# A change to a kernel

A Trainium2 kernel in Tile. Each change is traced through the code before it is run; then its result is given, and at the end why.

## The inputs

From the reference program:

~~~python
D_MODEL = 1024
BATCH = 1
SEQ = 256
DEPTH = 1
MIX_WIDTH = D_MODEL
POOL_WIDTH = MIX_WIDTH // 2
POOL_WINDOWS = (2, 4, 8, 16)
N_POOL_GROUPS = len(POOL_WINDOWS)
POOL_GROUP_DIM = POOL_WIDTH // N_POOL_GROUPS
ATTN_WIDTH = MIX_WIDTH - POOL_WIDTH
HEAD_DIM = 64
N_ATTN_HEADS = ATTN_WIDTH // HEAD_DIM
DILATED_BRANCHES = ((128, 1), (512, 4), (2048, 16))
ATTN_BLOCK = 128
IN_WIDTH = POOL_WIDTH + 3 * ATTN_WIDTH
N_REL_BUCKETS = 32
REL_MAX_EXACT = N_REL_BUCKETS // 2
REL_MAX_DISTANCE = 2048
N_EXPERTS = 32
TOP_K = 4
D_EXPERT = D_MODEL
SWIGLU_LIMIT = 7.0
SWIGLU_ALPHA = 1.702
MOE_BLOCK = 128
PLE_DIM = 256
NORM_EPS = 1e-6
NEG_INF = -1e30
DEPTH_2 = 2
EPS = 1e-6
ROPE_THETA = 10000.0
NEG_INF_2 = -1e30
D_FF = 2816
N_BRANCH = 3
MIX_WIDTH_2 = 512
MLA_HEADS = 8
MLA_Q_RANK = 256
MLA_KV_RANK = 128
MLA_NOPE = 64
MLA_ROPE = 32
MLA_V = 64
MLA_QK = MLA_NOPE + MLA_ROPE
ATTN_BLOCK_Q = 128
GDN_HEADS = 4
GDN_DK = 128
GDN_DV = 128
GDN_CONV = 4
GDN_CHUNK = 64
MOBA_HEADS = 8
def setup_inputs(seed=0):
    out = dict(first_inputs(seed))
    for name, value in second_inputs(seed + 1).items():
        if name != "x":
            out[name + "_2"] = value
    return out
def setup_inputs(seed=0):
    import zlib
    import numpy as np
    out = dict(_drawn_inputs(seed))
    spreads = {}
    factors = {'b_gate_up': 8.0,
     'b_down': 8.0,
     'g_ple': 5.631,
     'ffa_norm_2': 4.241,
     'mix_norm_2': 3.331,
     'mla_cq_norm_2': 8.0,
     'mla_ckv_norm_2': 8.0,
     'mla_q_norm_2': 8.0,
     'mla_k_norm_2': 8.0,
     'gdn_out_norm_2': 7.176,
     'moba_q_norm_2': 8.0,
     'moba_k_norm_2': 8.0,
     'ffb_norm_2': 5.158}
    for name, (base, spread) in spreads.items():
        noise = np.random.default_rng([zlib.crc32(name.encode()), seed]).standard_normal(out[name].shape)
        drawn = base * np.exp(spread * noise) if base else spread * noise
        out[name] = jnp.asarray(drawn.astype(out[name].dtype))
    for name, factor in factors.items():
        out[name] = (out[name] * factor).astype(out[name].dtype)
    return out
~~~

## The kernel

This version passes the check below. Parts that the changes do not touch are left out, as marked.

~~~python
import math
from contextlib import ExitStack, contextmanager
import numpy as np
import concourse.bass as bass
import concourse.tile as tile
from concourse import mybir
F32 = mybir.dt.float32
F32R = mybir.dt.float32r
BF = mybir.dt.bfloat16
I32 = mybir.dt.int32
U32 = mybir.dt.uint32
U8 = mybir.dt.uint8
AF = mybir.ActivationFunctionType
OP = mybir.AluOpType
AX = mybir.AxisListType
PSUM = bass.MemoryType.PSUM
DRAM = bass.MemoryType.DRAM
P = 128
S = 256
D = 1024
KD = D // P
E = 32
CAP = 64
T4 = 12
EPS = 1e-6
BIG = 1e30
DFF = 2816
SLOTS = 16
WARM = 14
BANKS = {"mm": 4, "at": 2, "gd": 2}
LEVELS = (1, 2, 4, 8, 16, 32, 64)
def consts():
    i = np.arange(P)
    r, c = i[:, None], i[None, :]
    parts = {
        "ident": np.eye(P),
        "upper": r <= c,
        "before": r < c,
        "ones": np.ones((P, P)),
        "mask_t": np.where(c < r, -BIG, 0.0),
        "causal": np.where(c > r, -BIG, 0.0),
        "iota64": np.broadcast_to(np.arange(CAP), (P, CAP)),
        "iota32": np.broadcast_to(np.arange(E), (P, E)),
    }
    for name, half in (("mla", 16), ("moba", 32)):
        pos = np.arange(S, dtype=np.float32)
        freq = np.float32(10000.0) ** (-np.arange(half, dtype=np.float32) * np.float32(2.0) / np.float32(2 * half))
        ang = pos[:, None] * freq[None, :].astype(np.float32)
        for fn, t in (("cos", np.cos(ang)), ("sin", np.sin(ang))):
# ... lines 50 to 52 left out
    off, at = {}, 0
# ... lines 54 to 58 left out
    t = np.arange(S)
    for g, w in enumerate((2, 4, 8, 16)):
        cnt = np.minimum(t + 1, w).astype(np.float32)
        m = (t[:, None] <= t[None, :]) & (t[:, None] > t[None, :] - w)
# ... lines 63 to 79 left out
CONST, OFF = consts()
GAINS = [("g_mix", "g_mix", 0, KD), ("pool_scale", "pool_scale", 0, 4), ("g_ffn", "g_ffn", 0, KD), ("g_ple", "g_ple", 0, KD),
         ("g_final", "g_final", None, KD)]
for _l in range(2):
    GAINS += [((n, _l), n + "_2", _l, w) for n, w in (("ffa_norm", KD), ("mix_norm", KD), ("ffb_norm", KD), ("mla_cq_norm", 2),
                                                     ("mla_ckv_norm", 1), ("gdn_out_norm", 1))]
GAINS += [("conv", "gdn_conv_2", None, 96)]
def layout(a):
    gains = np.concatenate([(a[n] if l is None else a[n][l]).reshape(-1, P) for _, n, l, _ in GAINS]).T
    turned = lambda v: v.T.reshape(-1, P, S).transpose(1, 0, 2).reshape(P, -1)
    bgu = a["b_gate_up"][0].reshape(E, 4, 512).transpose(1, 0, 2).reshape(4 * E, 512)
    out = {"l_gains": gains, "l_x": turned(a["x"][0]), "l_p": turned(a["p"][0, 0]), "l_bgu": bgu}
    return {k: np.ascontiguousarray(v) for k, v in out.items()}
class Net:
    def __init__(self, tc, a):
        self.tc, self.nc, self.a = tc, tc.nc, a
    def setup(self, ctx):
        nc, a = self.nc, self.a
        self.dram = ctx.enter_context(self.tc.tile_pool(name="dram", bufs=1, space=DRAM))
        self.keep = ctx.enter_context(self.tc.tile_pool(name="keep", bufs=1))
        self.x2 = self.keep.tile([P, 2, D], F32, name="x2")
        self.ps = ctx.enter_context(self.tc.tile_pool(name="ps", bufs=1, space=PSUM))
        self.ring = ctx.enter_context(self.tc.tile_pool(name="ring", bufs=3))
        k = self.keep
        self.zero = k.tile([P, 512], BF, name="zero")
        nc.gpsimd.memset(self.zero, 0.0)
        self.ready(AF.Exp)
        b = self.bank("gd")
        for _ in range(WARM):
            nc.tensor.matmul(b, self.zero[:, :P], self.zero, start=True, stop=True)
        self.cm = k.tile([P, CONST["c_main"].shape[1]], F32, name="cm")
        self.c = {n: self.cm[:, o:o + w] for n, (o, w) in OFF.items()}
        self.ident = self.c["ident"]
        cols = k.tile([P, sum(g[-1] for g in GAINS)], F32, name="cols")
        nc.scalar.dma_start(cols, a["l_gains"])
        nc.scalar.dma_start(self.cm[:, :P], a["c_main"][:, :P])
        self.cols, at = {}, 0
        for key, _, _, n in GAINS:
# ... lines 118 to 120 left out
    def ready(self, f):
        t = self.keep.tile([P, 1], F32, name="ready", tag="ready", bufs=2)
        self.nc.scalar.activation(t, self.zero[:, :1], f)
    def slot(self, dt=F32):
        return self.big.tile([P, 2048], dt, name="slot", tag="slot")
    def bank(self, kind="at"):
        return self.ps.tile([P, 512], F32, name="bank_" + kind, tag=kind, bufs=BANKS[kind])
    def gain(self, name):
        return lambda b: self.cols[name][:, b:b + 1]
    def consts2(self):
        nc, k = self.nc, self.keep
        self.cols["first_ffa"] = k.tile([P, KD], F32, name="first_ffa")
        nc.vector.tensor_mul(self.cols["first_ffa"], self.cols["g_final"], self.cols["ffa_norm", 0])
        for n, c in (("identb", "ident"), ("causb", "causal"), ("maskb", "mask_t")):
            t = k.tile([P, P], BF, name=n)
            nc.vector.tensor_copy(t, self.c[c])
            setattr(self, n, t)
    def rsqrt(self, pool, v, n, name):
        nc = self.nc
        s = pool.tile([P, n], I32, name=name + "_s", tag=f"rs_s{n}", bufs=2)
        nc.vector.tensor_scalar(s, v.bitcast(I32), 1, None, op0=OP.logical_shift_right)
        y = pool.tile([P, n], F32, name=name + "_y", tag=f"rs_y{n}", bufs=4)
        nc.vector.tensor_scalar(y.bitcast(I32), s, -1.0, float(0x5F3759DF), op0=OP.mult, op1=OP.add)
        t = pool.tile([P, n], F32, name=name + "_t", tag=f"rs_t{n}", bufs=2)
        for _ in range(3):
# ... lines 146 to 150 left out
    def rstd(self, pool, x, name, keep=None):
        return self.rms(pool, self.squares(pool, x, name), name, keep)
    def squares(self, pool, x, name):
        nc = self.nc
        ss = pool.tile([P, 2], F32, name=name + "_ss", tag="ss", bufs=2)
        for t in range(2):
            junk = pool.tile([P, D], F32, name=name + "_j", tag="junk", bufs=1)
            nc.scalar.activation(junk, x[:, t, :], AF.Square, accum_out=ss[:, t:t + 1])
        return ss
    def rms(self, pool, ss, name, keep=None):
        nc = self.nc
        v = pool.tile([P, 2], F32, name=name + "_v", tag="ssv", bufs=2)
        nc.vector.tensor_scalar(v, ss, 1.0 / D, EPS, op0=OP.mult, op1=OP.add)
        return self.rsqrt(keep or pool, v, 2, name)
    def row_bcast(self, bank, cols, n):
        nc = self.nc
        nc.tensor.matmul(bank, cols.to_broadcast([P, P]), self.ident, start=True, stop=True)
    def chunk(self, src, kk, n, between=()):
        nc = self.nc
        src = src if isinstance(src, list) else [src]
        step = min(kk, max(1, 2048 // n))
        half = max(1, 1024 // n)
        out = []
        for k0 in range(0, kk, step):
            m = min(step, kk - k0)
            st = self.ring.tile([P, 2048], F32, name="st", tag="st")
            v = st[:, :m * n].rearrange("p (k f) -> p k f", f=n)
            at = 0
            for ap in src:
                w = half if between else m
                for k1 in range(0, m, w):
                    i = nc.sync.dma_start(v[:, k1:k1 + w, at:at + ap.shape[1]],
                                          ap[(k0 + k1) * P:(k0 + k1 + w) * P, :].rearrange("(k p) f -> p k f", p=P))
                    self.loads.append(i)
                    if between:
                        between.pop(0)()
                at += ap.shape[1]
            for k1 in range(0, m, half):
                hm = min(half, m - k1)
                if self.wsp is None:
                    wh = self.slot(F32R)
                    wh, wl = wh[:, :1024], wh[:, 1024:]
                else:
                    wh = self.wsp.tile([P, 1024], F32R, name="wh", tag="wh")
                    wl = self.wsp.tile([P, 1024], F32R, name="wl", tag="wl")
                wh = wh[:, :hm * n].rearrange("p (k f) -> p k f", f=n)
                wl = wl[:, :hm * n].rearrange("p (k f) -> p k f", f=n)
                nc.scalar.copy(wh, v[:, k1:k1 + hm, :])
                nc.vector.tensor_sub(wl, v[:, k1:k1 + hm, :], wh.bitcast(F32))
                out += [(wh[:, k, :], wl[:, k, :]) for k in range(hm)]
        return out
    def dense(self, outs, xh, xl, w, start=True, stop=True, k0=0, ts=(0, 1)):
        nc = self.nc
        n = len(w)
        for k, (wh, wl) in enumerate(w):
            for t in ts:
                out = outs[t]
                sl = slice(t * P, (t + 1) * P)
                a, b = xh[:, k0 + k, sl], xl[:, k0 + k, sl]
                nc.tensor.matmul(out, a, wh, start=start and k == 0, stop=False)
                nc.tensor.matmul(out, a, wl, start=False, stop=False)
                nc.tensor.matmul(out, b, wh, start=False, stop=stop and k == n - 1)
    def dense_t(self, outs, xh, xl, w):
        nc = self.nc
        n = len(w)
        for k, (wh, wl) in enumerate(w):
            for f, out in enumerate(outs):
                a, b = wh[:, f * P:(f + 1) * P], wl[:, f * P:(f + 1) * P]
                kw = dict(skip_group_check=True)
                nc.tensor.matmul(out, a, xh[:, k, :], start=k == 0 and f % 2 == 0, stop=False, **kw)
                nc.tensor.matmul(out, a, xl[:, k, :], start=False, stop=False, **kw)
                nc.tensor.matmul(out, b, xh[:, k, :], start=False, stop=k == n - 1, **kw)
    def banks(self, n, w=512):
        return [self.bank("mm")[:, :w] for _ in range(n)]
    def halves(self):
        b = self.banks(2)
        return [b[f // 2][:, f % 2 * S:(f % 2 + 1) * S] for f in range(4)]
    def turn(self, x, nb, xh, xl, gain=None, b0=0, kinds=("at", "gd")):
        nc = self.nc
        x = x if isinstance(x, list) else [x[:, t, :] for t in range(2)]
# ... lines 231 to 250 left out
    def behind(self, *ins):
        with ExitStack() as s:
            for i in ins:
                s.enter_context(self.tc.issue_after(i.ins))
            yield
    def attention(self, pool, heads, scores, vals, oh, ol, bias=None, scale=None, kinds=("at",)):
        nc = self.nc
        kw = dict(skip_group_check=True)
        for h0 in range(0, heads, 2):
            kind = kinds[h0 // 2 % len(kinds)]
            es, ts = [], []
            for h in (h0, h0 + 1):
# ... lines 263 to 269 left out
                e = pool.tile([P, 3 * P], F32, name="at_e", tag="at_e", bufs=3)
# ... lines 271 to 274 left out
                m = pool.tile([P, 2], F32, name="at_m", tag="at_m", bufs=4)
# ... lines 276 to 279 left out
                l = pool.tile([P, 2], F32, name="at_l", tag="at_l", bufs=4)
# ... lines 281 to 283 left out
                r = pool.tile([P, 2], F32, name="at_r", tag="at_r", bufs=4)
# ... lines 285 to 288 left out
            for e in es:
# ... lines 290 to 292 left out
                eT = pool.tile([P, 3 * P], F32, name="at_t", tag="at_t", bufs=2)
# ... lines 294 to 304 left out
    def mixer1(self, x):
        nc, a = self.nc, self.a
        self.wsp = None
        with self.tc.tile_pool(name="m1", bufs=1, reuse_waits="tile") as pool:
# ... lines 309 to 311 left out
            def tokens_in(k0):
                nc.sync.dma_start(xt[:, k0:k0 + 4, :], turned[:, k0:k0 + 4, :])
                for k in range(k0, k0 + 4):
                    g = self.gain("g_mix")(k)
                    nc.scalar.activation(xh[:, k, :], xt[:, k, :], AF.Copy, scale=g)
                    nc.vector.scalar_tensor_tensor(xl[:, k, :], xt[:, k, :], g, xh[:, k, :].bitcast(F32), op0=OP.mult,
                                                   op1=OP.subtract)
            def x_in():
                for t in range(2):
                    nc.sync.dma_start(x[:, t, :], a["x"][0][t * P:(t + 1) * P, :])
# ... lines 322 to 329 left out
            rrow = pool.tile([P, S], F32, name="rrow")
# ... lines 331 to 342 left out
            def tokens(i):
                w = self.chunk(w_in[:, i * 512:(i + 1) * 512], KD, 512)
                y = vu[:, i // 3]
                bks = self.banks(2)
                self.dense(bks, xh, xl, w)
                for t, bk in enumerate(bks):
                    nc.scalar.activation(y[:, t, :], bk, AF.Copy, scale=r[:, t:t + 1])
                return y
            v = tokens(3)
            with self.tc.issue_after(self.loads[-1].ins):
# ... lines 353 to 356 left out
                wr = self.first.tile([P, KD, E], F32, name="wr")
                nc.sync.dma_start(wr, a["w_router"][0].rearrange("(k p) e -> p k e", p=P))
                brt = self.first.tile([P, E], F32, name="brt")
                nc.sync.dma_start(brt, a["b_router"][0:1, :].to_broadcast([P, E]))
                nc.sync.dma_start(self.cm[:, P:], a["c_main"][:, P:])
                self.bgu = self.pre.tile([P, 512], F32, name="bgu")
                nc.sync.dma_start(self.bgu, a["l_bgu"])
                self.bdn = self.pre.tile([E, D], F32, name="bdn", tag="bdn")
                nc.sync.dma_start(self.bdn, a["b_down"][0])
                self.masks = self.keep.tile([P, 14, P // 2], U8, name="masks")
# ... lines 367 to 370 left out
            def scores(h):
                o = (h % 2) * 64
                return qT[o:o + 64, h // 2, :], kT[o:o + 64, h // 2, :]
# ... lines 374 to 377 left out
            for g in range(4):
# ... lines 379 to 382 left out
                pt = pool.tile([P, S], F32, name="pt", tag="pt", bufs=2)
# ... lines 384 to 392 left out
            ss = pool.tile([P, 4], F32, name="ss4")
            hT = by_token(self.slot())
            for c in range(2):
# ... lines 396 to 404 left out
                for t in range(2):
                    junk = pool.tile([P, D], F32, name="rj", tag="junk", bufs=1)
# ... lines 407 to 410 left out
            self.lg = self.first.tile([P, 2, E], F32, name="lg")
# ... lines 412 to 430 left out
    def distances(self, pool):
        nc, a = self.nc, self.a
        rb = pool.tile([33, 8], F32, name="rb")
        nc.vector.memset(rb[32:33, :], 1.0)
        nc.scalar.dma_start(rb[:32, :], a["rel_bias"])
        oh = pool.tile([33, 384], F32, name="oh")
# ... lines 437 to 439 left out
        br = pool.tile([8, 384], F32, name="br")
        nc.vector.tensor_copy(br, bb[:8, :384])
        row = self.dram.tile([8, P, 384], F32, name="bias_128")
# ... lines 443 to 451 left out
    def route(self, pool, x):
# ... lines 453 to 456 left out
        G = keep.tile([P, 2, E], F32, name="G")
        rank = keep.tile([P, 2, E], F32, name="rank")
        M = pool.tile([P, 2, E], F32, name="M")
        sm = lambda shape, name, dt=F32: pool.tile([P] + shape, dt, name=name)
        mx, ix, ixf = sm([2, 8], "mx"), sm([2, 8], "ix", U32), sm([2, 8], "ixf")
# ... lines 462 to 467 left out
        eq = pool.tile([P, 2, 4, E], F32, name="eq")
# ... lines 469 to 474 left out
        nc.tensor.matmul(bk[:, :E], c["before"], M[:, 0, :], start=True, stop=True, skip_group_check=True)
        nc.tensor.matmul(bk[:, E:2 * E], c["before"], M[:, 1, :], start=False, stop=False, skip_group_check=True)
        nc.tensor.matmul(bk[:, E:2 * E], c["ones"], M[:, 0, :], start=False, stop=True, skip_group_check=True)
        for t in range(2):
            nc.tensor.matmul(bk[:1, 2 * E:3 * E], c["ones"][:, :1], M[:, t, :], start=False, stop=t == 1, skip_group_check=True)
# ... lines 480 to 483 left out
        most, mf = keep.tile([1, 1], I32, name="most"), pool.tile([1, 1], F32, name="most_f")
# ... lines 485 to 489 left out
        over = keep.tile([P, 2, E], F32, name="over")
        nc.vector.scalar_tensor_tensor(flat(over), flat(rank), float(CAP), flat(G), op0=OP.is_ge, op1=OP.mult)
        return G, rank, over, most
    def places(self, e0, r, rank):
        oh = self.pre.tile([P, 2, 2, CAP], F32, name="oh", tag="oh", bufs=2)
        for t in range(2):
            for o in range(2):
                self.nc.vector.tensor_scalar(oh[:, t, o, :], self.c["iota64"], rank[:, t, e0 + o:e0 + o + 1], r[:, t:t + 1],
                                             op0=OP.is_equal, op1=OP.mult)
        return oh
    def moe(self, x):
        nc, tc, r = self.nc, self.tc, self.r2
        first = self.biases(0)
        with tc.tile_pool(name="rt", bufs=1, reuse_waits="tile") as pool:
# ... lines 504 to 509 left out
        with tc.tile_pool(name="moe", bufs=1, reuse_waits="tile") as pool:
# ... lines 511 to 521 left out
    def down_bias(self, pool, G):
# ... lines 523 to 526 left out
        GT = pool.tile([E, S], F32, name="GT", tag="gt", bufs=1)
# ... lines 528 to 534 left out
    def rest(self, x, r, over, most):
        nc, a, tc, x2 = self.nc, self.a, self.tc, self.x2
        n = nc.values_load(most[0:1, 0:1], min_val=0, max_val=S)
        with tc.tile_pool(name="rest", bufs=1, reuse_waits="tile") as pool, tc.If(n > CAP):
            for t in range(2):
                hT = pool.tile([P, KD, P], F32, name="hT", tag="hT")
# ... lines 541 to 547 left out
                at = pool.tile([P, 1], F32, name="at", tag="at")
                nc.vector.memset(at, 0.0)
                with tc.For_i(0, E, 1) as e:
                    one = bass.ds(e, 1)
                    sel = pool.tile([P, E], F32, name="sel", tag="sel")
                    nc.vector.scalar_tensor_tensor(sel, self.c["iota32"], at, over[:, t, :], op0=OP.is_equal, op1=OP.mult)
                    gc = pool.tile([P, 1], F32, name="gc", tag="gc")
                    nc.vector.tensor_reduce(gc, sel, axis=AX.X, op=OP.add)
                    nc.vector.tensor_scalar(at, at, 1.0, None, op0=OP.add)
                    aT = pool.tile([P, KD, P], F32, name="aT", tag="aT")
                    for c in range(2):
                        cols = [slice(i * D + c * 512, i * D + (c + 1) * 512) for i in range(2)]
                        bias = pool.tile([P, 2, 512], F32, name="bias", tag="bias")
# ... lines 561 to 563 left out
                        for k in range(KD):
                            w = pool.tile([P, 2, 512], F32, name="w", tag="w")
# ... lines 566 to 570 left out
                        s = pool.tile([P, 512], F32, name="s", tag="s")
# ... lines 572 to 583 left out
                    for k in range(KD):
                        w = pool.tile([P, 2, 512], F32, name="w", tag="w")
# ... lines 586 to 592 left out
    def share(self, new=False):
        ring = len(self.turns) >= SLOTS if new else self.turns.pop(0)
        self.turns.append(ring)
        return self.ring.tile([P, 2048], F32, name="st", tag="st") if ring else self.slot()
# ... lines 597 to 609 left out
    def prefetch(self, n):
        with self.tc.issue_after(self.loads[-1].ins):
            for _ in range(n):
                self.fetch()
    def next_w(self):
        if not self.ahead:
            self.fetch()
        return self.ahead.pop(0)
    def biases(self, e):
        nc, b = self.nc, self.banks(2)
        for q in range(4):
            ro = (q % 2) * CAP
            sel = self.ident[:, q * E + e:q * E + e + 1].to_broadcast([P, CAP])
            nc.tensor.matmul(b[q // 2][ro:ro + CAP], sel, self.bgu, start=True, stop=False, skip_group_check=True)
        return b
    def pair(self, pool, e0, x, oh, G, rank, first):
        nc, c, x2 = self.nc, self.c, self.x2
        xe = pool.tile([P, KD, 2, CAP], F32, name="xe", tag="xe", bufs=2)
# ... lines 628 to 640 left out
        go = pool.tile([P, 2, 3, CAP], F32, name="go", tag="go", bufs=2)
        ya, yb = self.bank("at"), self.bank("at")
        for o in range(2):
# ... lines 644 to 655 left out
            g = pool.tile([P, 512], F32, name="g", tag="g", bufs=1)
            nc.vector.tensor_scalar(g, gb, 7.0, None, op0=OP.min)
            u = pool.tile([P, 512], F32, name="u", tag="u", bufs=1)
            nc.vector.tensor_scalar(u, ub, 7.0, -7.0, op0=OP.min, op1=OP.max)
            sg = pool.tile([P, 512], F32, name="sg", tag="sg", bufs=1)
            nc.scalar.activation(sg, g, AF.Sigmoid, scale=1.702)
            nc.vector.tensor_mul(g, g, sg)
            nc.vector.scalar_tensor_tensor(u, u, 1.0, g, op0=OP.add, op1=OP.mult)
            tb = self.bank("gd")
            for b in range(4):
                nc.tensor.transpose(tb[:, b * P:(b + 1) * P], u[:, b * P:(b + 1) * P], self.ident)
            aT = pool.tile([P, 4, 2, CAP], F32, name="aT", tag="aT", bufs=1)
            nc.scalar.copy(aT.rearrange("p a b c -> p (a b c)"), tb)
            for k in range(0, KD, 2):
                w = self.next_w()
# ... lines 671 to 677 left out
        ys = [pool.tile([P, 512], F32, name="ys", tag=n, bufs=1) for n in ("g", "sg")]
        nc.scalar.copy(ys[0], ya)
        nc.vector.tensor_copy(ys[1], yb)
        tb = self.bank("gd")
        for h in range(2):
            for t in range(2):
                nc.tensor.transpose(tb[:, h * S + t * P:h * S + (t + 1) * P], go[:, t, h:h + 2, :], self.ident)
        gt = pool.tile([P, 2, S], F32, name="gt", tag="gt", bufs=1)
        nc.scalar.copy(gt.rearrange("p a b -> p (a b)"), tb)
        for h in range(2):
            for t in range(2):
# ... lines 689 to 692 left out
    def embedded(self):
        nc, a = self.nc, self.a
        pt = self.pre.tile([P, 2, S], F32, name="pt", tag="bdn")
# ... lines 696 to 700 left out
        for h in range(2):
            for t, bk in enumerate(self.banks(2)):
                for k in range(2):
                    nc.tensor.matmul(bk, pt[:, k, t * P:(t + 1) * P], w[:, k, h * 512:(h + 1) * 512], start=k == 0, stop=k == 1)
                nc.scalar.copy(pr[:, t, h * 512:(h + 1) * 512], bk)
        return pr
    def ple(self, pool, x, pr):
        nc, a = self.nc, self.a
        w_gate = a["w_ple_gate"][0]
        with self.tc.issue_after(self.loads[-1].ins):
            w = self.chunk(w_gate[:, :512], KD, 512)
        xh, xl = (self.slot(F32R).rearrange("p (k s) -> p k s", s=S) for _ in range(2))
        self.turn(x, KD, xh, xl, self.gain("g_ple"))
        ss = pool.tile([P, 2], F32, name="ss3", tag="ss")
        for t in range(2):
            junk = pool.tile([P, D], F32, name="xe", tag="xe", bufs=2)
            nc.scalar.activation(junk, x[:, t, :], AF.Square, accum_out=ss[:, t:t + 1])
        r = self.rms(pool, ss, "r3")
        for h in range(2):
            if h:
                w = self.chunk(w_gate[:, 512:], KD, 512)
            bks = self.banks(2)
            self.dense(bks, xh, xl, w)
            for t, (n, bk) in enumerate(zip(("u", "sg"), bks)):
                sg = pool.tile([P, 512], F32, name="sg", tag=n, bufs=1)
                nc.scalar.activation(sg, bk, AF.Sigmoid, scale=r[:, t:t + 1])
                nc.vector.tensor_mul(sg, sg, pr[:, t, h * 512:(h + 1) * 512])
                xs = x[:, t, h * 512:(h + 1) * 512]
                nc.vector.tensor_add(xs, xs, sg)
    def final_norm(self, pool, x):
        nc, small = self.nc, self.small
        gf = pool.tile([P, D], F32, name="gf")
        nc.gpsimd.dma_start(gf, self.a["g_final"][None, :].to_broadcast([P, D]))
        normed = pool.tile([P, 2, D], F32, name="normed")
        v = small.tile([P, 2, 2], F32, name="v4", tag="v4")
        for t in range(2):
            nc.vector.tensor_mul(normed[:, t, :], x[:, t, :], gf)
            for i, y in enumerate((x, normed)):
                junk = small.tile([P, D], F32, name="sq4", tag="junk", bufs=1)
                nc.scalar.activation(junk, y[:, t, :], AF.Square, accum_out=v[:, i, t:t + 1])
        nc.vector.tensor_scalar(v, v, 1.0 / D, None, op0=OP.mult)
        nc.vector.tensor_scalar(v[:, 0, :], v[:, 0, :], EPS, None, op0=OP.add)
        nc.vector.scalar_tensor_tensor(v[:, 1, :], v[:, 0, :], EPS, v[:, 1, :], op0=OP.mult, op1=OP.add)
        r = self.rsqrt(small, v.rearrange("p i t -> p (i t)"), 4, "r4")
        for t in range(2):
            nc.gpsimd.tensor_scalar(x[:, t, :], normed[:, t, :], r[:, t:t + 1], None, op0=OP.mult)
        return r[:, 2:]
    def ffn(self, x, l, name, final=False, out=None):
        nc, a, tc = self.nc, self.a, self.tc
        w_in, w_out = a[name + "_w_in_2"][l], a[name + "_w_out_2"][l]
        with tc.tile_pool(name="ff", bufs=1, reuse_waits="tile") as pool:
            xh = pool.tile([P, KD, S], F32R, name="xh")
            xl = pool.tile([P, KD, S], F32R, name="xl")
            turned = self.turn(x, KD, xh, xl, self.gain("first_ffa" if final else (name + "_norm", l)))
            nb = DFF // P
            uh = pool.tile([P, nb, S], F32R, name="uh")
            ul = pool.tile([P, nb, S], F32R, name="ul")
            for f0 in range(0, DFF, 512):
                n = min(512, DFF - f0)
                m = n // P
                s = pool.tile([P, 4, S], F32, name="sg", tag="sg", bufs=2)
                for half in range(2):
                    w = self.chunk(w_in[:, half * DFF + f0:half * DFF + f0 + n], KD, n)
                    bs = [b.rearrange("p (f s) -> p f s", s=S) for b in self.banks(m // 2)]
                    self.dense_t([bs[f // 2][:, f % 2, :] for f in range(m)], xh, xl, w)
                    if f0 == half == 0:
                        with self.behind(*turned):
                            r = self.final_norm(pool, x) if final else self.rstd(self.small, x, "rf")
                        rh = self.small.tile([P, 2], F32, name="rf_h", tag="rf_h")
# ... lines 770 to 773 left out
                        rrow = pool.tile([P, 1, S], F32, name="rrow")
                        row = nc.vector.tensor_copy(rrow[:, 0, :], rb[:, :S])
                    for f, b in zip(range(0, m, 2), bs):
                        v = s[:, f:f + 2, :]
                        if half == 0:
                            nc.vector.tensor_tensor(v, b, rrow.to_broadcast([P, 2, S]), OP.mult)
                            nc.scalar.activation(v, v, AF.Silu)
                        else:
# ... lines 782 to 785 left out
            for c in range(2):
                ob = self.banks(2)
                for k0 in range(0, nb, 8):
                    kk = min(8, nb - k0)
                    w = self.chunk(w_out[k0 * P:(k0 + kk) * P, c * 512:(c + 1) * 512], kk, 512)
                    self.dense(ob, uh, ul, w, start=k0 == 0, stop=k0 + kk == nb, k0=k0)
                for t in range(2):
                    xs = x[:, t, c * 512:(c + 1) * 512]
                    nc.vector.scalar_tensor_tensor(xs, ob[t], rh[:, t:t + 1], xs, op0=OP.mult, op1=OP.add)
                    if out is not None:
                        nc.sync.dma_start(out[t * P:(t + 1) * P, c * 512:(c + 1) * 512], xs)
        return row
    def block2(self, x, out):
        tc = self.tc
        with (tc.tile_pool(name="small", bufs=2, reuse_waits="tile") as self.small,
              tc.tile_pool(name="tab", bufs=1, reuse_waits="tile") as tab,
              tc.tile_pool(name="wsp", bufs=3, reuse_waits="tile") as self.wsp):
            for l in range(2):
                begun = self.ffn(x, l, "ffa", l == 0)
                m = Mixer(self, x, l)
                with self.behind(begun):
                    m.tables(tab)
                with tc.tile_pool(name="mx", bufs=1, reuse_waits="tile") as pool:
                    m.run(pool)
                self.ffn(x, l, "ffb", out=out if l else None)
class Mixer:
    def __init__(self, net, x, l):
        self.n, self.nc, self.a, self.c, self.x, self.l = net, net.nc, net.a, net.c, x, l
        self.w_in = net.a["w_in_2"][l]
    def t2(self, tag, shape=(512,), dt=F32):
        t = self.pool.tile([P, 512], dt, name=tag, tag=tag, bufs={"g": 18, "gate": 3}[tag])
        if len(shape) == 3:
            return t[:, :math.prod(shape)].rearrange("p (h j i) -> p h j i", h=shape[0], i=shape[2])
        if len(shape) == 2:
            return t[:, :shape[0] * shape[1]].rearrange("p (a b) -> p a b", b=shape[1])
        return t[:, :shape[0]]
    def t4(self, shape, dt=F32):
        t = self.pool.tile([P, 1024], dt, name="t4", tag="t4", bufs=T4)
        n = shape[0] * shape[1]
        return t[:, :n].rearrange("p (a b) -> p a b", b=shape[1])
    def junk(self, n):
        return self.n.small.tile([P, D], F32, name="jk", tag="junk", bufs=1)[:, :n]
    def sm(self, n, name, bufs=1):
        return self.pool.tile([P, n], F32, name=name, tag=name, bufs=bufs)
    def cols(self, c0, n):
        return self.w_in[:, c0:c0 + n]
    def tables(self, tab):
        net, nc, a, c, l = self.n, self.nc, self.a, self.c, self.l
        row = {}
        for n, d in (("mla_q_norm_2", 96), ("mla_k_norm_2", 96), ("moba_q_norm_2", 64), ("moba_k_norm_2", 64),
                     ("gdn_a_log_2", 4), ("gdn_dt_bias_2", 4)):
            row[n] = tab.tile([P, d], F32, name=n)
            nc.scalar.dma_start(row[n], a[n][l:l + 1, :].to_broadcast([P, d]))
        self.al, self.dt = row["gdn_a_log_2"], row["gdn_dt_bias_2"]
        self.rot = {}
        for kind, half, o in (("mla", 16, 64), ("moba", 32, 0)):
            for n in "qk":
                t = tab.tile([P, 4, 2, half], F32, name=f"rot_{kind}_{n}")
                g = row[f"{kind}_{n}_norm_2"]
                for i, (fn, k) in enumerate((("cos", 0), ("sin", 0), ("cos", 1), ("sin", 1))):
                    nc.vector.tensor_tensor(t[:, i], c[f"{fn}_{kind}"].rearrange("p (t d) -> p t d", d=half),
                                            g[:, None, o + k * half:o + (k + 1) * half].to_broadcast([P, 2, half]), OP.mult)
                self.rot[kind + n] = t
        qk = tab.tile([P, 96], F32, name="qk")
        nc.vector.memset(qk, 1.0)
        nc.vector.tensor_mul(qk[:, :64], row["mla_q_norm_2"][:, :64], row["mla_k_norm_2"][:, :64])
        b = net.bank()
        nc.tensor.transpose(b[:96, :P], qk, net.ident)
        self.nope = tab.tile([96, 1], F32, name="nope")
        nc.vector.tensor_copy(self.nope, b[:96, 0:1])
    def run(self, pool):
        self.pool = pool
        net, nc, l = self.n, self.nc, self.l
        self.xh = pool.tile([P, KD, S], F32R, name="xh", tag="xh")
        self.xl = pool.tile([P, KD, S], F32R, name="xl", tag="xl")
        net.turn(self.x, KD, self.xh, self.xl, net.gain(("mix_norm", l)))
        self.r = net.rstd(net.small, self.x, "rm")
        self.rh = self.sm(2, "rh")
# ... lines 864 to 871 left out
    def first(self):
        net, nc = self.n, self.nc
        self.zc = self.pool.tile([P, 2, 424], F32, name="zc")
        w = net.chunk([self.cols(0, 416), self.cols(1952, 8)], KD, 424)
        bs = net.banks(2, 424)
        net.dense(bs, self.xh, self.xl, w)
        for t, b in enumerate(bs):
            nc.scalar.activation(self.zc[:, t, :], b, AF.Copy, scale=self.r[:, t:t + 1])
    def gdn_conv(self):
        net, nc, c, l = self.n, self.nc, self.c, self.l
        rb = net.bank("gd")
        for t in range(2):
            net.row_bcast(rb[:, t * P:(t + 1) * P], self.r[:, t:t + 1], P)
        rrow = self.sm(S, "rrow")
        nc.vector.tensor_copy(rrow, rb[:, :S])
        eb = self.sm(8, "eb").rearrange("p (t h) -> p t h", h=4)
        nc.scalar.activation(eb, self.zc[:, :, 416:420], AF.Exp, scale=-1.0)
        beta = self.sm(8, "beta").rearrange("p (t h) -> p t h", h=4)
        nc.vector.tensor_scalar(eb, eb, 1.0, None, op0=OP.add)
# ... lines 891 to 893 left out
        nc.vector.tensor_tensor(v.rearrange("p (t h) -> p t h", h=4), self.zc[:, :, 420:424],
                                self.dt[:, None, :].to_broadcast([P, 2, 4]), OP.add)
        av = self.sm(8, "sav")
        nc.vector.scalar_tensor_tensor(av, v, -1.0, v, op0=OP.mult, op1=OP.max)
        e = self.sm(8, "se")
        nc.scalar.activation(e, av, AF.Exp, scale=-1.0)
        den = self.sm(8, "sden")
        nc.vector.tensor_scalar(den, e, 2.0, None, op0=OP.add)
# ... lines 902 to 906 left out
        p = self.sm(8, "sp")
        nc.vector.tensor_scalar(p, z2, 1.0 / 17.0, None, op0=OP.mult)
        for k in range(7, 0, -1):
            nc.vector.scalar_tensor_tensor(p, p, 1.0 / (2 * k + 1), z2, op0=OP.add, op1=OP.mult)
        nc.vector.scalar_tensor_tensor(p, p, 1.0, z, op0=OP.add, op1=OP.mult)
        nc.vector.tensor_scalar(v, v, 0.0, None, op0=OP.max)
        nc.vector.scalar_tensor_tensor(p, p, 2.0, v, op0=OP.mult, op1=OP.add)
        ea = self.sm(4, "ea")
        nc.scalar.activation(ea, self.al, AF.Exp)
        g = self.sm(8, "sg").rearrange("p (t h) -> p t h", h=4)
        nc.vector.scalar_tensor_tensor(g, p.rearrange("p (t h) -> p t h", h=4), -1.0,
                                       ea[:, None, :].to_broadcast([P, 2, 4]), op0=OP.mult, op1=OP.mult)
        gb = net.bank("gd")
        for t in range(2):
            nc.tensor.matmul(gb[:, t * 4:t * 4 + 4], c["upper"], g[:, t, :], start=True, stop=True)
        gc, ngc = self.sm(8, "gc"), self.sm(8, "ngc")
        nc.vector.tensor_copy(gc, gb[:, :8])
        nc.vector.tensor_scalar(ngc, gc, -1.0, None, op0=OP.mult)
        self.e1 = self.sm(4, "e1")
        nc.scalar.activation(self.e1, gc[:, 4:8], AF.Exp)
        self.gc, self.ngc, self.g = gc, ngc, g
        self.qk = [[], []]
        self.w = [self.t2("g", (4, P)) for _ in range(2)]
        sb = net.bank("gd")
        for i in range(3):
            w = net.chunk(self.cols(416 + 512 * i, 512), KD, 512)
            bs = net.halves()
            net.dense_t(bs, self.xh, self.xl, w)
            for h, b in enumerate(bs):
                cx = self.t2("g", (S + 3,))
                nc.gpsimd.memset(cx[:, :3], 0.0)
                nc.vector.tensor_mul(cx[:, 3:], b, rrow)
                y = self.t2("g", (S,))
                tap = lambda s: net.gain("conv")((l * 4 + s) * 12 + i * 4 + h)
                nc.scalar.activation(y, cx[:, 0:S], AF.Copy, scale=tap(0))
                for s in range(1, 4):
                    nc.vector.scalar_tensor_tensor(y, cx[:, s:s + S], tap(s), y, op0=OP.mult, op1=OP.add)
                th = self.t2("g", (S,))
                nc.scalar.activation(th, y, AF.Tanh, scale=0.5)
                if i < 2:
                    if h % 2 == 0:
                        self.qk[i].append(self.t2("g", (2, S)))
                    d = self.qk[i][-1][:, h % 2, :]
                    nc.vector.scalar_tensor_tensor(d, th, 1.0, y, op0=OP.add, op1=OP.mult)
                    sq = self.t2("g", (S,))
                    nc.scalar.activation(sq, d, AF.Square)
                    for t in range(2):
                        k = i * 8 + t * 4 + h
                        nc.tensor.matmul(sb[:, k:k + 1], sq[:, t * P:(t + 1) * P], c["ones"][:, 0:1], start=True, stop=True)
                else:
                    nc.vector.scalar_tensor_tensor(th, th, 1.0, y, op0=OP.add, op1=OP.mult)
                    tb = net.bank("gd")
                    for t in range(2):
                        nc.tensor.transpose(tb[:, t * P:(t + 1) * P], th[:, t * P:(t + 1) * P], net.ident)
                    for t in range(2):
                        nc.scalar.activation(self.w[t][:, h, :], tb[:, t * P:(t + 1) * P], AF.Copy,
                                             scale=wv[:, t * 4 + h:t * 4 + h + 1])
            if i == 1:
                ss = self.sm(16, "l2s")
                nc.vector.tensor_scalar(ss, sb[:, :16], 4.0 * EPS, None, op0=OP.add)
                rk = net.rsqrt(net.small, ss, 16, "l2")
                self.rq = self.sm(8, "rq")
                nc.vector.tensor_scalar(self.rq, rk[:, :8], float(P ** -0.5), None, op0=OP.mult)
                rk, ss = rk[:, 8:], ss[:, 8:]
                self.cb = self.sm(8, "cb")
                nc.vector.scalar_tensor_tensor(self.cb, rk, -1.0, rk, op0=OP.mult, op1=OP.mult)
                nc.vector.tensor_mul(self.cb, self.cb, bf)
                wv = self.sm(8, "wv")
                nc.vector.scalar_tensor_tensor(wv, ss, -0.5, rk, op0=OP.mult, op1=OP.mult)
    def gdn_delta(self):
        net, nc, c = self.n, self.nc, self.c
        q = lambda h, t: self.qk[0][h // 2][:, h % 2, t * P:(t + 1) * P]
        k = lambda h, t: self.qk[1][h // 2][:, h % 2, t * P:(t + 1) * P]
        four = lambda col: col[:, :, None].to_broadcast([P, 4, P])
        heads = lambda b: b.rearrange("p (h j) -> p h j", j=P)
        flat = lambda x: x.rearrange("p h j -> p (h j)")
        def blocks(x, lv, s):
            return x.rearrange("p h (j s i) -> p h j s i", s=2, i=2 ** lv)[:, :, :, s, :]
        def put(x, xt, lv, z, zt):
            for d, v, m, s in ((x, z, lv, 0), (xt, zt, 7 + lv, 1)):
                if v is None:
                    continue
                n = 64 >> lv
                mask = net.masks[:, m, :].rearrange("p (j i) -> p j i", j=n)[:, None, :, :]
                nc.vector.copy_predicated(blocks(d, lv, s), mask.to_broadcast([P, 4, n, 2 ** lv]), v)
        NT, X, XT, QD = [], [], [], []
        for t in range(2):
            sl = slice(t * 4, t * 4 + 4)
            R = net.bank("gd")
            kw = dict(skip_group_check=True)
            nc.tensor.matmul(R, net.identb, net.maskb[:, None, :].to_broadcast([P, 4, P]), start=True, stop=False, **kw)
            for h in range(4):
                nc.tensor.matmul(R[:, h * P:(h + 1) * P], self.g[:, t, h:h + 1].to_broadcast([P, P]), c["upper"],
                                 start=False, stop=True, **kw)
            D = self.t2("g", (4, P))
# ... lines 1002 to 1009 left out
            G = net.bank("gd")
            for h in range(4):
                nc.tensor.matmul(G[:, h * P:(h + 1) * P], k(h, t), k(h, t), start=True, stop=True)
            nt = self.t2("g", (4, P))
            nc.vector.tensor_mul(flat(nt), G, flat(D))
            tb = net.bank("gd")
            for h in range(4):
                nc.tensor.transpose(tb[:, h * P:(h + 1) * P], nt[:, h, :], net.ident)
            xx, xt = self.t2("g", (4, P)), self.t2("g", (4, P))
            idb = net.ident[:, None, :].to_broadcast([P, 4, P])
            nc.gpsimd.tensor_copy(xx, idb)
            nc.gpsimd.tensor_copy(xt, idb)
            put(xx, xt, 0, blocks(heads(tb), 0, 0), blocks(nt, 0, 1))
            NT.append(nt), X.append(xx), XT.append(xt)
            QK = net.bank("gd")
            for h in range(4):
                nc.tensor.matmul(QK[:, h * P:(h + 1) * P], k(h, t), q(h, t), start=True, stop=True)
            nc.vector.tensor_mul(flat(D), QK, flat(D))
            QD.append(D)
            if t == 0:
                tb = net.bank("gd")
                for h in range(4):
                    nc.tensor.transpose(tb[:, h * P:(h + 1) * P], k(h, 0), net.ident)
                kdec = self.t2("g", (4, P))
                nc.vector.tensor_tensor(kdec, heads(tb), four(kd), OP.mult)
        ys = [self.t2("g", (4, P)) for _ in range(2)]
        for y in ys:
            nc.gpsimd.memset(y, 0.0)
        for lv in range(1, 7):
            w = 2 ** lv
            for t in range(2):
                Y = net.bank("gd")
                for h in range(4):
                    nc.tensor.matmul(Y[:, h * 64:(h + 1) * 64], NT[t][:, h, :], blocks(X[t], lv, 0)[:, h], start=True,
                                     stop=True)
                compact = lambda b, o: b[:, o:o + S].rearrange("p (h j i) -> p h j i", h=4, i=w)
                y = ys[t]
                nc.scalar.copy(blocks(y, lv, 0), compact(Y, 0))
                Z = net.bank("gd")
# ... lines 1049 to 1054 left out
        def four_mm(lhs, rhs):
            b = net.bank("gd")
            for h in range(4):
                nc.tensor.matmul(b[:, h * P:(h + 1) * P], lhs(h), rhs(h), start=True, stop=True)
            return b
        u0, st, rhs, u1, qs = (self.t2("g", (4, P)) for _ in range(5))
        nc.scalar.copy(flat(u0), four_mm(lambda h: XT[0][:, h, :], lambda h: self.w[0][:, h, :]))
        nc.scalar.copy(flat(st), four_mm(lambda h: kdec[:, h, :], lambda h: u0[:, h, :]))
        b = four_mm(lambda h: k(h, 1), lambda h: st[:, h, :])
        for h in range(4):
            nc.vector.scalar_tensor_tensor(rhs[:, h, :], b[:, h * P:(h + 1) * P], self.e1[:, h:h + 1], self.w[1][:, h, :],
                                           op0=OP.mult, op1=OP.add)
        nc.scalar.copy(flat(u1), four_mm(lambda h: XT[1][:, h, :], lambda h: rhs[:, h, :]))
        b = four_mm(lambda h: q(h, 1), lambda h: st[:, h, :])
        nc.vector.tensor_tensor(qs, heads(b), four(self.e1), OP.mult)
        self.go = []
        for t, u in ((0, u0), (1, u1)):
            b = four_mm(lambda h: QD[t][:, h, :], lambda h: u[:, h, :])
            o = self.t2("g", (4, P))
            if t == 0:
                nc.scalar.copy(flat(o), b)
            else:
                nc.vector.tensor_add(flat(o), flat(qs), b)
            self.go.append(o)
    def gdn_out(self):
        net, nc, l = self.n, self.nc, self.l
        w = net.chunk(self.cols(1960, 512), KD, 512)
        zz = []
        bs = net.banks(2)
        net.dense(bs, self.xh, self.xl, w)
        for t, b in enumerate(bs):
            th, z = self.t2("g"), self.t2("g")
            nc.scalar.activation(th, b, AF.Tanh, scale=self.rh[:, t:t + 1])
            nc.scalar.activation(z, b, AF.Copy, scale=self.r[:, t:t + 1])
            nc.vector.scalar_tensor_tensor(z, th, 1.0, z, op0=OP.add, op1=OP.mult)
            zz.append(z)
        ss = self.sm(8, "os")
        for t in range(2):
            for h in range(4):
                nc.scalar.activation(self.junk(P), self.go[t][:, h, :], AF.Square, accum_out=ss[:, t * 4 + h:t * 4 + h + 1])
        v = self.sm(8, "ov")
        nc.vector.tensor_mul(v, ss, self.rq)
# ... lines 1097 to 1101 left out
        for t in range(2):
            d = self.o_gdn[t]
            nc.vector.tensor_tensor(self.go[t], self.go[t],
                                    ro[:, t * 4:t * 4 + 4][:, :, None].to_broadcast([P, 4, P]), OP.mult)
            nc.vector.tensor_mul(d, d, zz[t])
        self.gon = self.sm(1, "gon")
        nc.vector.tensor_scalar(self.gon, net.gain(("gdn_out_norm", l))(0), 0.5, None, op0=OP.mult)
    def squares(self, x, ss):
        nc = self.nc
        h, d = x.shape[1:]
        sq = self.junk(h * d).rearrange("p (h d) -> p h d", d=d)
        nc.scalar.activation(sq, x, AF.Square)
        nc.vector.tensor_reduce(ss, sq, axis=AX.X, op=OP.add)
    def rope(self, x, tab):
        nc = self.nc
        heads, half = x.shape[2], x.shape[3] // 2
        x1, x2 = x[:, :, :, :half], x[:, :, :, half:]
        c1, s1, c2, s2 = (tab[:, i, :, None, :].to_broadcast([P, 2, heads, half]) for i in range(4))
        t = [self.t2("gate", (2, heads, half)) for _ in range(2)]
        nc.vector.tensor_tensor(t[0], x1, s1, OP.mult)
        nc.vector.tensor_tensor(t[1], x2, s2, OP.mult)
        nc.vector.tensor_tensor(x1, x1, c1, OP.mult)
        nc.vector.tensor_tensor(x2, x2, c2, OP.mult)
        nc.vector.tensor_tensor(x1, x1, t[1], OP.subtract)
        nc.vector.tensor_tensor(x2, x2, t[0], OP.add)
    def mla(self):
        net, nc, a, l, pool = self.n, self.nc, self.a, self.l, self.pool
# ... lines 1129 to 1143 left out
        q = pool.tile([P, 2, 8, 96], F32, name="mq", tag="mq")
        k = pool.tile([P, 2, 8, 96], F32, name="mk", tag="mk")
# ... lines 1146 to 1196 left out
    def moba(self):
        net, nc, pool = self.n, self.nc, self.pool
# ... lines 1199 to 1228 left out
        def scores(h):
            o = (h % 2) * 64
            return qT[o:o + 64, h // 2, :], kT[o:o + 64, h // 2, :]
        net.attention(pool, 8, scores, vv, *self.o_moba, scale=rq.rearrange("p (t h) -> p t h", h=8))
    def gate(self, b, h):
        net, nc = self.n, self.nc
        wg = net.chunk(self.cols(4008 + b * D + h * 512, 512), KD, 512)
        gbs = net.banks(2)
        net.dense(gbs, self.xh, self.xl, wg)
        th = [self.t2("gate") for _ in range(2)]
        for s, t, gb in zip(th, range(2), gbs):
            nc.scalar.activation(s, gb, AF.Tanh, scale=self.rh[:, t:t + 1])
        return th
    def join(self):
        net, nc, a, l, pool, x = self.n, self.nc, self.a, self.l, self.pool, self.x
# ... lines 1244 to 1260 left out
        mh = pool.tile([P, KD, S], F32R, name="mh", tag="xh")
        ml = pool.tile([P, KD, S], F32R, name="ml", tag="xl")
# ... lines 1263 to 1270 left out
def body(tc, a, out):
    nc = tc.nc
    with ExitStack() as ctx:
        n = Net(tc, a)
        n.setup(ctx)
        with tc.tile_pool(name="x1", bufs=1) as pool:
            x = pool.tile([P, 2, D], F32, name="x")
            n.first = pool
            with tc.tile_pool(name="big", bufs=SLOTS, reuse_waits="tile") as n.big, tc.tile_pool(name="pre", bufs=1) as n.pre:
# ... lines 1280 to 1283 left out
INS = [
# ... lines 1285 to 1290 left out
def kernel(**inputs):
# ... lines 1292 to 1298 left out
    for name, v in given.items():
        v = np.ascontiguousarray(v)
        arrays[f"in_{name}_dram"] = v
        args[name] = nc.dram_tensor(f"in_{name}_dram", v.shape, mybir.dt.from_np(v.dtype), kind="ExternalInput").ap()
    out = nc.dram_tensor("out_0_dram", (1, S, D), F32, kind="ExternalOutput").ap()
# ... lines 1304 to 1308 left out
~~~

## The check

Each version is built for the chip and then run in the instruction-level simulator with its race detector on. The run must end, and the outputs must be finite and agree with the reference within bounds. A version can fail by a data race, a semaphore race, a deadlock, NaN or inf, wrong values, a read of memory that it has not written, or a refusal by the build. The simulator fills memory that was never written with NaN and refuses most reads of bytes that still belong to an earlier tile. Tile gives a tile its slot at its first write; tiles of one tag take their slots in the order in which the code first writes them, while other ready work may be reordered; a deadlock over slots is found when the kernel is built.

## Change 1, to the kernel above

~~~diff
--- before.py
+++ after.py
@@ -22,6 +22,7 @@
 E = 32
 CAP = 64
 T4 = 12
+G2 = 16
 EPS = 1e-6
 BIG = 1e30
 DFF = 2816
@@ -813,7 +814,7 @@
         self.n, self.nc, self.a, self.c, self.x, self.l = net, net.nc, net.a, net.c, x, l
         self.w_in = net.a["w_in_2"][l]
     def t2(self, tag, shape=(512,), dt=F32):
-        t = self.pool.tile([P, 512], dt, name=tag, tag=tag, bufs={"g": 18, "gate": 3}[tag])
+        t = self.pool.tile([P, 512], dt, name=tag, tag=tag, bufs={"g": G2, "gate": 3}[tag])
         if len(shape) == 3:
             return t[:, :math.prod(shape)].rearrange("p (h j i) -> p h j i", h=shape[0], i=shape[2])
         if len(shape) == 2:
@@ -928,39 +929,43 @@
         self.qk = [[], []]
         self.w = [self.t2("g", (4, P)) for _ in range(2)]
         sb = net.bank("gd")
+        padded = [self.pool.tile([P, 2, S + 3], F32, name="padded", tag="padded", bufs=2) for _ in range(2)]
+        for cx in padded:
+            nc.gpsimd.memset(cx[:, :, :3], 0.0)
         for i in range(3):
             w = net.chunk(self.cols(416 + 512 * i, 512), KD, 512)
-            bs = net.halves()
-            net.dense_t(bs, self.xh, self.xl, w)
-            for h, b in enumerate(bs):
-                cx = self.t2("g", (S + 3,))
-                nc.gpsimd.memset(cx[:, :3], 0.0)
-                nc.vector.tensor_mul(cx[:, 3:], b, rrow)
-                y = self.t2("g", (S,))
-                tap = lambda s: net.gain("conv")((l * 4 + s) * 12 + i * 4 + h)
-                nc.scalar.activation(y, cx[:, 0:S], AF.Copy, scale=tap(0))
+            bs = [b.rearrange("p (f s) -> p f s", s=S) for b in net.banks(2)]
+            net.dense_t([b[:, f, :] for b in bs for f in range(2)], self.xh, self.xl, w)
+            for h, cx, b in zip((0, 2), padded, bs):
+                nc.vector.tensor_tensor(cx[:, :, 3:], b, rrow[:, None, :].to_broadcast([P, 2, S]), OP.mult)
+                y = self.t2("g", (2, S))
+                tap = lambda s, j: net.gain("conv")((l * 4 + s) * 12 + i * 4 + h + j)
+                for j in range(2):
+                    nc.scalar.activation(y[:, j, :], cx[:, j, 0:S], AF.Copy, scale=tap(0, j))
                 for s in range(1, 4):
-                    nc.vector.scalar_tensor_tensor(y, cx[:, s:s + S], tap(s), y, op0=OP.mult, op1=OP.add)
-                th = self.t2("g", (S,))
+                    for j in range(2):
+                        nc.vector.scalar_tensor_tensor(y[:, j, :], cx[:, j, s:s + S], tap(s, j), y[:, j, :], op0=OP.mult,
+                                                       op1=OP.add)
+                th = self.t2("g", (2, S))
                 nc.scalar.activation(th, y, AF.Tanh, scale=0.5)
                 if i < 2:
-                    if h % 2 == 0:
-                        self.qk[i].append(self.t2("g", (2, S)))
-                    d = self.qk[i][-1][:, h % 2, :]
-                    nc.vector.scalar_tensor_tensor(d, th, 1.0, y, op0=OP.add, op1=OP.mult)
-                    sq = self.t2("g", (S,))
-                    nc.scalar.activation(sq, d, AF.Square)
-                    for t in range(2):
-                        k = i * 8 + t * 4 + h
-                        nc.tensor.matmul(sb[:, k:k + 1], sq[:, t * P:(t + 1) * P], c["ones"][:, 0:1], start=True, stop=True)
+                    nc.vector.scalar_tensor_tensor(y, th, 1.0, y, op0=OP.add, op1=OP.mult)
+                    self.qk[i].append(y)
+                    nc.scalar.activation(th, y, AF.Square)
+                    for j in range(2):
+                        for t in range(2):
+                            k = i * 8 + t * 4 + h + j
+                            nc.tensor.matmul(sb[:, k:k + 1], th[:, j, t * P:(t + 1) * P], c["ones"][:, 0:1], start=True, stop=True)
                 else:
                     nc.vector.scalar_tensor_tensor(th, th, 1.0, y, op0=OP.add, op1=OP.mult)
                     tb = net.bank("gd")
-                    for t in range(2):
-                        nc.tensor.transpose(tb[:, t * P:(t + 1) * P], th[:, t * P:(t + 1) * P], net.ident)
-                    for t in range(2):
-                        nc.scalar.activation(self.w[t][:, h, :], tb[:, t * P:(t + 1) * P], AF.Copy,
-                                             scale=wv[:, t * 4 + h:t * 4 + h + 1])
+                    for j in range(2):
+                        for t in range(2):
+                            nc.tensor.transpose(tb[:, (2 * j + t) * P:(2 * j + t + 1) * P], th[:, j, t * P:(t + 1) * P], net.ident)
+                    for j in range(2):
+                        for t in range(2):
+                            nc.scalar.activation(self.w[t][:, h + j, :], tb[:, (2 * j + t) * P:(2 * j + t + 1) * P], AF.Copy,
+                                                 scale=wv[:, t * 4 + h + j:t * 4 + h + j + 1])
             if i == 1:
                 ss = self.sm(16, "l2s")
                 nc.vector.tensor_scalar(ss, sb[:, :16], 4.0 * EPS, None, op0=OP.add)
~~~

### Trace

1. The diff in order, without judgement.
 - A module constant `G2 = 16` is added.
 - `t2` takes its "g" count from `G2`, so tag "g" goes from 18 slots to 16, each [P, 512] F32, 2048 bytes per partition.
 - `padded` is new: two tiles [P, 2, 259] under tag "padded" with bufs=2, whose three leading columns are zeroed once by GpSimd.
 - The projection banks come from `net.banks(2)` viewed as (f s), in place of `net.halves()`.
 - The convolution handles two heads per trip, with `y` and `th` as (2, S) "g" tiles. `cx` and `sq` leave tag "g".
 - For i < 2, `y` itself becomes the q/k tile and `th` receives the squares.
 - For i = 2 each trip has one "gd" bank that takes four transposes, and four scaled copies per trip fill `self.w`.

2. Who writes `padded` before it is read? `nc.gpsimd.memset(cx[:, :, :3], 0.0)` writes columns 0..2 of both rows. `cx[:, :, 3:]` is 256 columns and is written by the `tensor_tensor` with `rrow`. The taps read `cx[:, j, s:s + S]` for s = 0..3, that is columns 0..258. Every byte has a writer. Over i = 0, 1, 2 only columns 3.. are rewritten, so the zeros survive, and Tile's access history orders each rewrite after the earlier tap reads.

3. Are the new operands legal? The VectorE multiply has one PSUM input, `b` as [P, 2, S], and one SBUF input, `rrow[:, None, :].to_broadcast([P, 2, S])`. The Trainium skill allows at most one tensor input from PSUM on VectorE, so this holds. GpSimd touches only SBUF. The outputs are F32.

4. Do the indices still name the same heads? The pairs are h = 0 with bank 0 and h = 2 with bank 1. `[b[:, f, :] for b in bs for f in range(2)]` gives heads 0, 1, 2, 3, as `halves` did, and `start=k == 0 and f % 2 == 0` still fires on the first half of each bank. The gain index is `(l * 4 + s) * 12 + i * 4 + h + j`, so i = 1, h = 2, j = 1 gives head 3. `self.qk[i].append(y)` runs twice per i, and `self.qk[0][h // 2][:, h % 2, ...]` in `gdn_delta` finds head 3 at tile 1, row 1. Columns of `sb` are `i * 8 + t * 4 + h + j`, covering 0..15 over i = 0, 1. The indices agree.

5. Does overwriting `y` and `th` lose a value? `y` = (th + 1) * y is elementwise on equal addresses. `th` is rewritten by Square only after that op has read it, an order Tile's dependency tracking supplies. The square matmuls then read `th`. Each `sb` matmul uses start=True, which clears the bank's bits but not the finished columns' data. That is sound, since no column accumulates across instructions.

6. The value path: `tb` takes blocks 2 * j + t, that is 0..3, 512 columns, one full bank. The copies write `self.w[t][:, h + j, :]`, so four heads are filled over two trips. By then `sb` has had its last reader at i = 1, so both "gd" banks can serve.

7. Does tag "g" fit 16 slots? In the convolution, two `w`, four q/k tiles and a few transient `y`/`th` stay far below that. At the end of `gdn_conv`, six tiles are live: `self.w[0]`, `self.w[1]`, two of `self.qk[0]`, two of `self.qk[1]`.

8. `gdn_delta`, t = 0, allocates `D = self.t2("g", (4, P))`, `nt`, `xx`, `xt` and `kdec`. `D` goes to QD, the next three to NT, X, XT. Live: 6 + 5 = 11. Trip t = 1 adds `D`, `nt`, `xx`, `xt`: 15. Lines 1002 to 1009 are left out; a further tile there could only add to this.

9. Then `ys = [self.t2("g", (4, P)) for _ in range(2)]` with `nc.gpsimd.memset(y, 0.0)` asks for slots 16 and 17. Can one of the fifteen have been released by then? The later readers are as follows.
 - `self.w[0]` is read for `u0`, and `self.w[1]` for `rhs`.
 - Both k tiles are read by `k(h, 1)`, and both q tiles by `q(h, 1)`; every q/k tile holds both t.
 - `kdec` is read for `st`, and both QD for the outputs.
 - Both XT are read for `u0` and `u1`.
 - Both NT and X are read inside the level loop.

 None is finished. `ys[0]` takes the last slot and `ys[1]` finds none. The former count of 18 covers 17, so it agrees with this tally.

10. Could t = 0's half of the loop run ahead, finish, and release NT[0], X[0] and `ys[0]`? Its work does not read `ys[1]`, so the "gd" banks must be checked; `BANKS` gives that tag two. The order of first writes at level 1 is Y(t0), Z(t0), Y(t1), Z(t1), then level 2's Y(t0). `nc.scalar.copy(blocks(y, lv, 0), compact(Y, 0))` at t = 1 writes `ys[1]` and is behind its memset, so Y(t1) keeps its bank. The lines that fill Z are left out, but either case ends alike. If Z(t1) needs `ys[1]`, level 2's Y(t0) stands behind it in the tag order. If it does not, the remaining bank can pass through level 2's t = 0 work, until level 2's Y(t1) takes it and is also held by a copy into `ys[1]`. No bank is then left for the following Z. So t = 0 cannot reach level 6.

11. Is some earlier release hidden behind the loop? `u0` needs the finished XT[0], and through `u0` come `st`, `rhs` and the last reads of k, q, `w` and `kdec`. All of these stand behind level 6. The memset of `ys[1]` waits for a slot, the slot waits for the loop's end, and the loop waits for the memset. The loop closes on every schedule.

12. Space: two padded tiles take 2 * 2080 = 4160 bytes (2072 each, padded to a multiple of 32) against the 4096 that two "g" slots give back. The growth is small.

13. Weighing: the rewritten convolution's indices, pad bytes, overwrites and operands hold. The cut of tag "g" to 16 meets a count of 17 tiles live at once in `gdn_delta`, which the diff does not touch. That is certain rather than possible, and it is met when the kernel is built, before any value is computed. The forecast is a deadlock over slots at the memset of the second `ys` tile.

Verdict before the run: it deadlocks (chance of passing: 4 in 100).

### Result

The version deadlocked.

~~~text
DeadlockException: Deadlock detected!
Tile g_8819 (needed by I-8821, InstMemset from kernel.py::1042) is waiting for a slot of tag 'g' (without tag= or offset=, a tile's tag is its name) of pool 'mx' (bufs=16); all of that tag's slots are held by g_7793, g_7794, g_7919, g_7937, g_8073, g_8091, g_8741, g_8756, g_8763, g_8764, g_8780, g_8788, g_8799, g_8806, g_8807, g_8818.
Tile st_9954 (needed by I-9955, InstDMACopy from kernel.py::183) is waiting for a slot of tag 'st' (without tag= or offset=, a tile's tag is its name) of pool 'ring' (bufs=3); all of that tag's slots are held by st_9842, st_9906, st_9944.
Tile bank_mm_9852 (needed by I-9854, InstMatmult from kernel.py::211) is waiting for a slot of tag 'mm' of pool 'ps' (bufs=4); all of that tag's slots are held by bank_mm_9593, bank_mm_9594, bank_mm_9804, bank_mm_9805.
Tile wh_9848 (needed by I-9850, InstTensorCopy from kernel.py::199) is waiting for a slot of tag 'wh' (without tag= or offset=, a tile's tag is its name) of pool 'wsp' (bufs=3); all of that tag's slots are held by wh_9834, wh_9838, wh_9844.
If the tiles on a line above must be live at the same time, raise bufs= for their tag or give some of them another tag.
  line 1309, in kernel: with tile.TileContext(nc, schedule_with_timeline_sim=True) as tc:
~~~

## Trying a fix

Step 9 found it: g_8819 at the memset of line 1042 is `ys[1]`, and the 16 named holders are that step's fifteen tiles plus `ys[0]`, g_8818. A repair can remove one; `kdec` fits a "gate" slot, so `G2` and `padded` stay.

~~~diff
--- before.py
+++ after.py
@@ -1036,5 +1036,5 @@
                 for h in range(4):
                     nc.tensor.transpose(tb[:, h * P:(h + 1) * P], k(h, 0), net.ident)
-                kdec = self.t2("g", (4, P))
+                kdec = self.t2("gate", (4, P))
                 nc.vector.tensor_tensor(kdec, heads(tb), four(kd), OP.mult)
         ys = [self.t2("g", (4, P)) for _ in range(2)]
~~~

Without `kdec`, fourteen "g" tiles and two `ys` fill exactly 16 slots. After the levels, ten earlier tiles plus five new ones make 15, and one output makes 16. No space is added. `kdec` needs one of three "gate" slots; `rope` and `gate` take two each. The risk is a left-out line that holds all three, or an extra "g" tile among the lines that fill `Z`; both look unlikely. Chance of passing: 88 in 100.

The patched version passed the check.

The run confirms that 16 "g" slots suffice once `kdec` sits under "gate", and that no left-out line needs a slot too many, which the forecast could only call likely; nothing was run on a chip. The patch cures the fault for the check and adds no slot. It gives up one of three "gate" slots while `kdec` lives. The try's 16 after the levels is a sum of tiles and not a live count: `self.w[0]` and `XT[0]` are last read for `u0`, before `st` is written, so fewer than 16 need be live there. Raising `G2` to 17 is another place, but only with space freed elsewhere in SBUF for its 2048 bytes; untested.

## Why change 1 failed

Tiles of one tag that are live together need as many slots as there are tiles; the message's closing line says so. Before the change the tag's 18 slots covered the 17 tiles live in `gdn_delta`, with one to spare. Taking `cx` and `sq` out of "g" freed nothing there, because both were dead before `gdn_delta` began, so the cut to 16 had no counterpart at the fullest point.

On a chip. The build stops while the instructions are being ordered, so no program exists and nothing reaches a chip.

The trace in hindsight. The forecast was right, by the right cause. Steps 7 to 9 decided it, and the listed holders bear out their count. Step 10 rested partly on the left-out lines that fill `Z` and treated both cases; the result fits it. Step 8 left open a further tile in the omitted lines; the sixteen holders leave no room for one held at that point. Steps 2 and 4 to 6, on pad columns, indices and overwrites, were not tested by the first result, since the build stopped first. The patched version keeps the paired convolution and `padded` as the change wrote them, and its pass bears those steps out.

To carry over. When a change lowers the `bufs` of a shared tag, count the tiles that must be live together at the tag's fullest point, including functions the diff leaves untouched.
